# A change to a kernel

A Trainium2 kernel in Tile. Each change is traced through the code before it is run; then its result is given, and at the end why.

## The inputs

From the reference program:

~~~python
D_MODEL = 1024
BATCH = 1
SEQ = 512
DEPTH = 2
HEAD_DIM = 64
ROT_DIM = HEAD_DIM // 4
ROPE_THETA = 500000.0
Q_BLOCK = 128
EPS = 1e-6
NEG = -1e30
PLE_DIM = 256
DA_HEADS = 4
DA_QK = DA_HEADS * 2 * HEAD_DIM
DA_VDIM = 2 * HEAD_DIM
DA_WIDTH = DA_HEADS * DA_VDIM
DSA_HEADS = 8
DSA_WIDTH = DSA_HEADS * HEAD_DIM
IDX_HEADS = 8
IDX_DIM = 64
DSA_TOPK_MAX = 256
NSA_GROUPS = 2
NSA_HPG = 4
NSA_HEADS = NSA_GROUPS * NSA_HPG
NSA_WIDTH = NSA_HEADS * HEAD_DIM
KV_C = NSA_GROUPS * HEAD_DIM
CMP_LEN = 32
CMP_STRIDE = 16
CMP_HIDDEN = 128
SLC_BLOCK = 64
SLC_TOPN_MAX = 16
WINDOW = 512
FORCE_SCORE = 1e4
BRANCH_WIDTH = 512
N_BRANCH = 3
IN_SPLITS = (
    DA_QK, DA_QK, DA_WIDTH, BRANCH_WIDTH,
    DSA_WIDTH, HEAD_DIM, HEAD_DIM, BRANCH_WIDTH,
    IDX_HEADS * IDX_DIM, IDX_DIM, IDX_HEADS,
    NSA_WIDTH, KV_C, KV_C, KV_C, KV_C, KV_C, KV_C,
    BRANCH_WIDTH, NSA_HEADS * 3,
    N_BRANCH * D_MODEL,
)
N_IN = sum(IN_SPLITS)
kernel_name = "hybrid_diff_dsa_nsa_trunk"
def setup_inputs(seed: int = 0) -> dict:
    key = jax.random.key(seed)
    ks = jax.random.split(key, 20)
    def nrm(k, shape, scale):
        return jax.random.normal(k, shape, jnp.float32) * scale
    L, D = DEPTH, D_MODEL
    return {
        "x": nrm(ks[0], (BATCH, SEQ, D), 1.0),
        "p": nrm(ks[1], (DEPTH, BATCH, SEQ, PLE_DIM), 1.0),
        "positions": jnp.broadcast_to(jnp.arange(SEQ, dtype=jnp.int32)[None, :], (BATCH, SEQ)),
        "norm_g": 1.0 + nrm(ks[2], (L, D), 0.02),
        "w_in": nrm(ks[3], (L, D, N_IN), D ** -0.5),
        "diff_lambda": nrm(ks[4], (L, 4, HEAD_DIM), 0.1),
        "diff_subln_g": 1.0 + nrm(ks[5], (L, DA_VDIM), 0.02),
        "cmp_pe_k": nrm(ks[6], (L, CMP_LEN, HEAD_DIM), 0.1),
        "cmp_w1_k": nrm(ks[7], (L, CMP_LEN, HEAD_DIM, CMP_HIDDEN), (CMP_LEN * HEAD_DIM) ** -0.5),
        "cmp_w2_k": nrm(ks[8], (L, CMP_HIDDEN, HEAD_DIM), CMP_HIDDEN ** -0.5),
        "cmp_pe_v": nrm(ks[9], (L, CMP_LEN, HEAD_DIM), 0.1),
        "cmp_w1_v": nrm(ks[10], (L, CMP_LEN, HEAD_DIM, CMP_HIDDEN), (CMP_LEN * HEAD_DIM) ** -0.5),
        "cmp_w2_v": nrm(ks[11], (L, CMP_HIDDEN, HEAD_DIM), CMP_HIDDEN ** -0.5),
        "w_up": nrm(ks[12], (L, N_BRANCH, BRANCH_WIDTH, D), BRANCH_WIDTH ** -0.5),
        "w_out": nrm(ks[13], (L, D, D), D ** -0.5),
        "ple_norm_g": 1.0 + nrm(ks[14], (L, D), 0.02),
        "w_ple": nrm(ks[15], (L, PLE_DIM, D), PLE_DIM ** -0.5),
        "w_ple_gate": nrm(ks[16], (L, D, D), D ** -0.5),
        "final_norm_g": 1.0 + nrm(ks[17], (D,), 0.02),
    }
def setup_inputs(seed=0):
    import zlib
    import numpy as np
    out = dict(_drawn_inputs(seed))
    spreads = {}
    factors = {'norm_g': 3.873,
     'diff_subln_g': 8.0,
     'cmp_pe_k': 8.0,
     'cmp_w1_k': 3.009,
     'cmp_w2_k': 2.949,
     'cmp_pe_v': 5.053,
     'ple_norm_g': 117.28,
     'final_norm_g': 23.841}
    for name, (base, spread) in spreads.items():
        noise = np.random.default_rng([zlib.crc32(name.encode()), seed]).standard_normal(out[name].shape)
        drawn = base * np.exp(spread * noise) if base else spread * noise
        out[name] = __import__('jax').numpy.asarray(drawn.astype(out[name].dtype))
    for name, factor in factors.items():
        out[name] = (out[name] * factor).astype(out[name].dtype)
    return out
~~~

## The kernel

This version passes the check below. Parts that the changes do not touch are left out, as marked.

~~~python
import itertools
import math
import numpy as np
import concourse.bacc as bacc
import concourse.bass as bass
import concourse.tile as tile
from concourse import mybir
from concourse._compat import with_exitstack
from concourse.bass_utils import run_bass_kernel_spmd
F32 = mybir.dt.float32
F32R = mybir.dt.float32r
I32 = mybir.dt.int32
AF = mybir.ActivationFunctionType
ALU = mybir.AluOpType
AX = mybir.AxisListType
L, D, S, P = 2, 1024, 512, 128
KT, NQ = D // P, S // P
EPS = 1e-6
NEG = -1e30
USED = -3e38
NCMP, CW = 31, 32
ROUNDS = 16
NQB = 6
PV_LAG = 3
POOL_OUT = (2, 5)
A_TOPK = (0, 0, 1, 1)
C_TOPK = (0, 0, 1, 1)
NRAW = 4
NWS = 4
LO_V = 4
NKB = 10
THETA = 500000.0
SPLITS = (
    ("a_q", 512), ("a_k", 512), ("a_v", 512), ("a_g", 512),
    ("b_q", 512), ("b_k", 64), ("b_v", 64), ("b_g", 512),
    ("i_q", 512), ("i_k", 64), ("i_w", 8),
    ("c_q", 512), ("c_kc", 128), ("c_vc", 128), ("c_ks", 128), ("c_vs", 128),
    ("c_kw", 128), ("c_vw", 128), ("c_g", 512), ("c_bg", 24), ("merge", 3072),
)
OFF = {}
_o = 0
for _n, _w in SPLITS:
    OFF[_n] = (_o, _w)
    _o += _w
def _cols(name, lo=0, n=None):
    o, w = OFF[name]
    return np.arange(o + lo, o + lo + (w - lo if n is None else n))
CPERM = np.concatenate([np.arange((g * 4 + t) * 64, (g * 4 + t) * 64 + 64) for t in range(4) for g in range(2)])
def _feature_tiles():
    tiles = {}
    for t in range(4):
        tiles["IQ", t] = _cols("i_q", 128 * t, 128)
# ... lines 53 to 68 left out
FT = _feature_tiles()
UNIT = {k: i for i, k in enumerate(FT)}
# ... lines 71 to 78 left out
NU = len(UNIT)
TOKC = np.concatenate([_cols("i_w"), _cols("c_bg"), _cols("b_v"), _cols("c_vs"), _cols("c_vw")])
NTOK = len(TOKC)
SM = {}
# ... lines 83 to 87 left out
NSM = _o
CO = {}
# ... lines 90 to 93 left out
NCO = _o
SWAP = list(range(8, 16)) + list(range(8)) + list(range(16, 32))
def _parts(value, widths):
    out, rest = [], value
    for bits in widths:
        e = math.floor(math.log2(abs(rest)))
        q = 2.0 ** (e - bits + 1)
        part = math.floor(rest / q) * q
        out.append(float(part))
        rest -= part
    out.append(float(np.float32(rest)))
    return out
@with_exitstack
def trunk_kernel(ctx, tc, xT, pT, pos, freq, W, WK, small, con, out):
    nc = tc.nc
    V, G, A, T = nc.vector, nc.gpsimd, nc.scalar, nc.tensor
    PS = bass.MemoryType.PSUM
    Q_LO, ROPE_ADD, BR_LO = G, V, V
    cp = ctx.enter_context(tc.tile_pool(name="cp", bufs=1))
    lp = ctx.enter_context(tc.tile_pool(name="lp", bufs=1))
    bp = ctx.enter_context(tc.tile_pool(name="bp", bufs=8))
    wp = ctx.enter_context(tc.tile_pool(name="wp", bufs=2))
    sp = ctx.enter_context(tc.tile_pool(name="sp", bufs=4))
    pp = ctx.enter_context(tc.tile_pool(name="pp", bufs=3, space=PS))
    dp = ctx.enter_context(tc.tile_pool(name="dp", bufs=1, space=bass.MemoryType.DRAM))
    uid = [0]
    def nm(s):
        uid[0] += 1
        return "%s_%d" % (s, uid[0])
    def sb(tag, shape=(P, S), dt=F32, pool=None, bufs=None):
        return (pool or sp).tile(list(shape), dt, tag=tag, name=nm(tag), bufs=bufs)
    def ps(tag, bufs):
        return pp.tile([P, S], F32, tag=tag, name=nm(tag), bufs=bufs)
    def mm_ps():
        return ps("mm", 3)
    def at_ps():
        return ps("at", 5)
    sc_ps = tr_ps = pv_ps = at_ps
    def tmp(dt=F32):
        return sb("t", dt=dt, bufs=5)
    def f(t):
        return t.bitcast(F32)
    posi = cp.tile([P, NQ], I32, name="posi")
    nc.scalar.dma_start(posi, pos)
    inv = cp.tile([P, 8], F32, name="inv")
    nc.scalar.dma_start(inv, freq)
    consts = cp.tile([P, NCO], F32, name="consts")
    ident = consts[:, CO["ident"][0] : CO["ident"][1]]
    mask = consts[:, CO["mask"][0] : CO["mask"][1]]
    cmask = consts[:, CO["cmask"][0] : CO["cmask"][1]]
    valid = consts[:, CO["valid"][0] : CO["valid"][1]]
    ones = cp.tile([P, P], F32, name="ones")
    V.memset(ones, 1.0)
    def rsqrt(y, v, n):
        h = sb("ni", (P, n), I32, bufs=2)
        t = sb("nt", (P, n), bufs=2)
        V.tensor_scalar(h, v.bitcast(I32), 1, None, ALU.logical_shift_right)
        V.tensor_scalar(y.bitcast(I32), h, -1.0, 1597463007.0, ALU.mult, ALU.add)
        for _ in range(3):
            V.tensor_tensor(t, y, y, ALU.mult)
            V.scalar_tensor_tensor(t, t, -0.5, v, ALU.mult, ALU.mult)
            V.scalar_tensor_tensor(y, t, 1.5, y, ALU.add, ALU.mult)
    def square(sums, x):
        sq = tmp()
        A.activation(sq, x, AF.Square)
        sums["n"] = sums.get("n", 0) + 1
        if 1 < sums["n"] < KT:
            before = sums.get("acc", sums.get("last"))
            if "acc" not in sums:
                sums["acc"] = sb("g", bufs=3)
            V.tensor_tensor(sums["acc"], before, sq, ALU.add)
        sums["last"] = sq
    def rms_stats(sums):
        pst = tr_ps()
        for b in range(NQ):
            c = slice(b * P, (b + 1) * P)
            T.matmul(pst[:, b : b + 1], sums["acc"][:, c], ones[:, 0:1], start=True, stop=False)
            T.matmul(pst[:, b : b + 1], sums["last"][:, c], ones[:, 0:1], start=False, stop=True)
        ms = sb("ms", (P, NQ), bufs=2)
        V.tensor_scalar(ms, pst[:, 0:NQ], 1.0 / D, EPS, ALU.mult, ALU.add)
        rstd = sb("rstd", (P, NQ), bufs=2)
        rsqrt(rstd, ms, NQ)
        prb = tr_ps()
        dg = tmp()
        for b in range(NQ):
            V.tensor_scalar(dg[:, b * P : (b + 1) * P], ident, rstd[:, b : b + 1], None, ALU.mult)
        T.matmul(prb, ones, dg, start=True, stop=True)
        R = sb("R", bufs=1)
        A.copy(R, prb)
        return rstd, R, prb
    lo_turn = [0]
    def load_raw(src):
        raw = sb("raw", (P, S), pool=wp, bufs=NRAW)
        nc.sync.dma_start(raw[:, : src.shape[1]], src)
        return raw
    def weights(src, n):
        his, los = [], []
        step = S // n * n
        for c in range(0, src.shape[1], step):
            w = min(step, src.shape[1] - c)
            raw = load_raw(src[:, c : c + w])
            hi = sb("whi", (P, S), F32R, pool=wp, bufs=NWS)
            lo = sb("wlo", (P, S), F32R, pool=wp, bufs=NWS)
            A.copy(hi[:, :w], raw[:, :w])
            lo_turn[0] += 1
            eng = V if lo_turn[0] % LO_V == 0 else G
            eng.tensor_tensor(lo[:, :w], raw[:, :w], f(hi)[:, :w], ALU.subtract)
            his += [hi[:, k : k + n] for k in range(0, w, n)]
            los += [lo[:, k : k + n] for k in range(0, w, n)]
        return his, los
    posf = cp.tile([P, NQ], F32, name="posf")
    ang = cp.tile([P, NQ, 8], F32, name="ang")
    kk = cp.tile([P, NQ, 8], F32, name="kk")
    MAGIC = 12582912.0
    PI = 3.1415925
    sin8 = cp.tile([P, NQ, 8], F32, name="sin8")
    cos8 = cp.tile([P, NQ, 8], F32, name="cos8")
    nsin8 = cp.tile([P, NQ, 8], F32, name="nsin8")
    A.activation(sin8[:, 0, 0:1], ones[:, 0:1], AF.Sin)
    def angles():
        V.tensor_copy(posf, posi)
        V.tensor_tensor(ang, posf[:, :, None].to_broadcast([P, NQ, 8]),
                        inv[:, None, :].to_broadcast([P, NQ, 8]), ALU.mult)
        for period, widths in ((2 * math.pi * 4096, (7,) * 7), (2 * math.pi, (12, 12))):
            V.tensor_scalar(kk, ang, float(np.float32(1.0 / period)), None, ALU.mult)
            V.tensor_scalar(kk, kk, MAGIC, None, ALU.add)
            V.tensor_scalar(kk, kk, -MAGIC, None, ALU.add)
            for part in _parts(period, widths):
                V.scalar_tensor_tensor(ang, kk, -part, ang, ALU.mult, ALU.add)
        V.tensor_scalar(ang, ang, PI, -PI, ALU.min, ALU.max)
        A.activation(sin8, ang, AF.Sin)
        V.tensor_scalar(kk, ang, -1.0, None, ALU.mult)
        V.tensor_tensor(kk, kk, ang, ALU.max)
        V.tensor_scalar(kk, kk, -1.0, math.pi / 2, ALU.mult, ALU.add)
        A.activation(cos8, kk, AF.Sin)
        V.tensor_scalar(nsin8, sin8, -1.0, None, ALU.mult)
    base = []
    def rope_tables(R):
        scaled = []
        for name, fill, first, second in (("cosb", 1.0, cos8, cos8), ("sinb", 0.0, nsin8, sin8)):
            ex = tmp()
            exv = ex.rearrange("p (b h d) -> p b h d", b=NQ, h=2)
            G.memset(ex, fill)
            for h in range(2):
                V.tensor_copy(exv[:, :, h, 0:8], first)
                V.tensor_copy(exv[:, :, h, 8:16], second)
            pt = tr_ps()
            for b in range(NQ):
                T.transpose(pt[:, b * P : (b + 1) * P], ex[:, b * P : (b + 1) * P], ident)
            tb = tmp()
            A.copy(tb, pt)
            dt = dp.tile([P, S], F32, name=name)
            nc.scalar.dma_start(dt, tb)
            base.append(dt)
            scaled.append(sb(name, bufs=1))
            V.tensor_tensor(scaled[-1], pt, R, ALU.mult)
        return scaled
    sums = {}
    for l in range(L):
        sm = lp.tile([P, NSM], F32, tag="small", name=nm("small"))
        nc.scalar.dma_start(sm, small[l])
        def par(name, a=0, n=None):
            s0, s1 = SM[name]
            return sm[:, s0 + a : (s1 if n is None else s0 + a + n)]
        have = {}
        if l == 0:
            have["w"] = weights(W[l, UNIT["IKBK", 0]], P)
            xs = []
            for d in range(KT):
                t = sb("X", pool=bp)
                nc.sync.dma_start(t, xT[:, d, :])
                xs.append(t)
            nc.scalar.dma_start(consts, con)
            resid = [xT[:, d, :] for d in range(KT)]
        else:
            resid = []
            for d in range(KT):
                t = dp.tile([P, S], F32, name="res%d" % d)
                nc.scalar.dma_start(t, xs[d])
                resid.append(t)
        def scaled_split(xs, gname):
            his, los = [], []
            for d in range(KT):
                hi = sb("HI", dt=F32R, pool=bp)
                lo = sb("LO", dt=F32R, pool=bp)
                g = par(gname, d, 1)
                A.activation(hi, xs[d], AF.Copy, scale=g)
                V.scalar_tensor_tensor(lo, xs[d], g, f(hi), ALU.mult, ALU.subtract)
                his.append(hi)
                los.append(lo)
            return his, los
        HI, LO = scaled_split(xs, "ng")
        if l == 0:
            angles()
        def tok_product(pieces, n, evac, banks):
            banks = [bank() for bank in banks]
            for q in range(4):
                hi, lo = weights(pieces[q], n)
                for b in range(NQ):
                    c = slice(b * P, (b + 1) * P)
                    for k in range(2):
                        kt = 2 * q + k
                        T.matmul(banks[b][:, :n], HI[kt][:, c], hi[k], start=kt == 0, stop=False)
                        T.matmul(banks[b][:, :n], LO[kt][:, c], hi[k], start=False, stop=False)
                        T.matmul(banks[b][:, :n], HI[kt][:, c], lo[k], start=False, stop=kt == KT - 1)
                        yield 3 * n / 2400.0
            for b in range(NQ):
                evac(b, banks[b])
        def statistics():
            if l == 0:
                for t in xs:
                    square(sums, t)
            rstd, R, _ = rms_stats(sums)
            if l == 0:
                Cr, Sr = rope_tables(R)
            else:
                Cr, Sr = sb("cosb", bufs=1), sb("sinb", bufs=1)
                for t, b in ((Cr, base[0]), (Sr, base[1])):
                    nc.scalar.dma_start(t, b)
                    V.tensor_tensor(t, t, R, ALU.mult)
            rhalf = sb("rhalf", (P, NQ), bufs=1)
            V.tensor_scalar(rhalf, rstd, 0.5, None, ALU.mult)
            have.update(rstd=rstd, R=R, Cr=Cr, Sr=Sr, rhalf=rhalf)
        iw = sb("iw", (P, NQ, 8), bufs=1)
        gate = sb("gate", (P, NQ, 24), bufs=1)
        BV = [sb("BV%d" % b, (P, 3, 64), F32R, bufs=1) for b in range(NQ)]
        VS = [sb("VS%d" % b, (P, 4, 64), F32R, bufs=1) for b in range(NQ)]
        VW = [sb("VW%d" % b, (P, 4, 64), F32R, bufs=1) for b in range(NQ)]
        def evac_tok(b, bank):
            r, rhalf = have["rstd"][:, b : b + 1], have["rhalf"]
            V.tensor_scalar(iw[:, b, :], bank[:, 0:8], r, 8.0 ** -0.5 * 64.0 ** -0.5, ALU.mult, ALU.mult)
            A.activation(gate[:, b, :], bank[:, 8:32], AF.Tanh, scale=rhalf[:, b : b + 1])
            A.activation(BV[b][:, 0, :], bank[:, 32:96], AF.Copy, scale=r)
            V.tensor_copy(BV[b][:, 2, :], f(BV[b])[:, 0, :])
            V.scalar_tensor_tensor(BV[b][:, 1, :], bank[:, 32:96], r, f(BV[b])[:, 0, :], ALU.mult, ALU.subtract)
            for dst, c in ((VS[b], 96), (VW[b], 224)):
                src = bank[:, c : c + 128].rearrange("p (g d) -> p g d", g=2)
                A.activation(dst[:, 0:4:3, :], src, AF.Copy, scale=r)
                V.scalar_tensor_tensor(dst[:, 1:3, :], src, r, f(dst)[:, 0:4:3, :], ALU.mult, ALU.subtract)
        def product(dst, wh, wl, xh, xl):
            n = len(wh)
            for k in range(n):
                T.matmul(dst, wh[k], xh[k], start=k == 0, stop=False)
                T.matmul(dst, wh[k], xl[k], start=False, stop=False)
                T.matmul(dst, wl[k], xh[k], start=False, stop=k == n - 1)
                yield 0.65
        def proj(key, xh=None, xl=None):
            hi, lo = have.pop("w", None) or weights(W[l, UNIT[key]], P)
            p = mm_ps()
            yield from product(p, hi, lo, xh or HI, xl or LO)
            return p
        def result(gen):
            while True:
                try:
                    next(gen)
                except StopIteration as e:
                    return e.value
        def rope(p):
            z, sh = tmp(), tmp()
            V.stream_shuffle(sh, p, SWAP)
            V.tensor_tensor(z, p, Cr, ALU.mult)
            G.tensor_tensor(sh, sh, Sr, ALU.mult)
            ROPE_ADD.tensor_tensor(z, z, sh, ALU.add)
            return z
        def split(z, tag, bufs, scale=1.0, eng=V):
            hi, lo = sb(tag, dt=F32R, bufs=bufs), sb(tag, dt=F32R, bufs=bufs)
            if scale == 1.0:
                A.copy(hi, z)
                eng.tensor_tensor(lo, z, f(hi), ALU.subtract)
            else:
                A.activation(hi, z, AF.Copy, scale=scale)
                V.scalar_tensor_tensor(lo, z, scale, f(hi), ALU.mult, ALU.subtract)
            return hi, lo
        def stacks(z):
            e, o = sb("Q", dt=F32R, bufs=NQB), sb("Q", dt=F32R, bufs=NQB)
            A.copy(e[0:64], z[0:64])
            A.copy(o[64:128], z[64:128])
            Q_LO.tensor_tensor(e[64:128], z[0:64], f(e)[0:64], ALU.subtract)
            Q_LO.tensor_tensor(o[0:64], z[64:128], f(o)[64:128], ALU.subtract)
            return e, o
        def dup(z, r, scale):
            h, w = sb("K", dt=F32R, bufs=NKB), sb("K", dt=F32R, bufs=NKB)
            a, b = (slice(0, 64), slice(64, 128)) if r == 0 else (slice(64, 128), slice(0, 64))
            A.activation(h[a], z[a], AF.Copy, scale=scale)
            A.activation(h[b], z[a], AF.Copy, scale=scale)
            V.scalar_tensor_tensor(w[a], z[a], scale, f(h)[a], ALU.mult, ALU.subtract)
            G.tensor_scalar(w[b], f(w)[a], 1.0, 0.0, ALU.mult, ALU.add)
            return h, w
        def qk(dst, q, k, i):
            n = P * (i + 1)
            c = slice(i * P, (i + 1) * P)
            T.matmul(dst[:, :n], q[:, c], k[0][:, :n], start=True, stop=False)
            T.matmul(dst[:, :n], q[:, c], k[1][:, :n], start=False, stop=True)
        POFF = [0, 128, 384, 768]
        QK_US = [0.22, 0.22, 0.33, 0.44]
        TR_US = [0.44, 0.33, 0.22, 0.11]
        def causal(i):
            return mask[:, 384 - i * P : 512]
        def softmax_parts(pt, i, sc, m, st):
            n = P * (i + 1)
            blk = pt[:, POFF[i] : POFF[i] + n]
            mn = sb("mx", (P, 1), bufs=8)
            have["reduced"] = V.tensor_tensor_reduce(blk, sc[:, :n], m, 1.0, -NEG, ALU.add, ALU.min, mn)
            A.activation(blk, blk, AF.Exp, bias=mn, scale=-1.0, accum_out=st[:, i : i + 1])
        def fold(o, pvb, r):
            a, b = (slice(0, 64), slice(64, 128)) if r == 0 else (slice(64, 128), slice(0, 64))
            t = tmp()
            A.copy(t[a], pvb[b])
            V.tensor_tensor(o[a], pvb[a], t[a], ALU.add)
        def branch_tile(o):
            h, w = sb("BRh", dt=F32R, bufs=5), sb("BRl", dt=F32R, bufs=5)
            A.copy(h, o)
            BR_LO.tensor_tensor(w, o, f(h), ALU.subtract)
            return h, w
        first = [result(proj(key)) for key in (("IKBK", 0), ("IQ", 0))]
        statistics()
        rstd, R, Cr, Sr = (have[k] for k in ("rstd", "R", "Cr", "Sr"))
# ... lines 411 to 414 left out
        lsum = sb("lsum", (P, 2), bufs=1)
        V.tensor_reduce(lsum, lpr.rearrange("p (a d) -> p a d", a=2), AX.X, ALU.add)
        A.activation(lsum, lsum, AF.Exp)
        nlam = sb("nlam", (P, 1), bufs=1)
# ... lines 419 to 421 left out
        V.tensor_scalar(sub, par("sub"), 1.0 - lam_init, None, ALU.mult)
        def silu_gate(key):
            p = yield from proj(key)
            z, th = tmp(), tmp()
            V.tensor_tensor(z, p, R, ALU.mult)
            A.activation(th, z, AF.Tanh, scale=0.5)
            g = sb("g", bufs=3)
            V.scalar_tensor_tensor(g, th, 1.0, z, ALU.add, ALU.mult)
            have[key] = g
        def stacked(key):
            p = yield from proj(key)
            have[key] = stacks(rope(p))
        def keys(key, one, two):
            p = yield from proj(key)
            z = rope(p)
            have[one] = dup(z, 0, -0.125)
            have[two] = dup(z, 1, -0.125)
        def c_query(t):
# ... lines 440 to 462 left out
            have["pc", t] = pc
        def compressed(key, pe):
            p = yield from proj((key, 0))
            kv = tmp()
            V.tensor_tensor(kv, p, R, ALU.mult)
            bl = sb("P", (P, 1280), bufs=3)
# ... lines 469 to 477 left out
            have[key, 0] = blv
        def compressed2(key, unit):
            blv = have[key, 0]
            ph = mm_ps()
# ... lines 482 to 499 left out
        def compressed_k():
            hk = have["KC", 1]
            pk = mm_ps()
            T.matmul(pk[:, : 2 * NCMP], par("w2k"), hk[:, : 2 * NCMP], start=True, stop=True)
            KCb = sb("KCb", (P, 64), bufs=1)
            G.memset(KCb, 0.0)
            for g in range(2):
                rows = slice(64 * g, 64 * g + 64)
                V.tensor_copy(KCb[rows, g * CW : g * CW + NCMP], pk[rows, g * NCMP : (g + 1) * NCMP])
            have["KCb"] = KCb
            yield 0.3
# ... lines 511 to 530 left out
        def merge(n, d):
            p = yield from proj(("M%d" % n, d))
            th = tmp()
            V.tensor_tensor(th, p, R, ALU.mult)
            A.activation(th, th, AF.Tanh, scale=0.5)
            if ("raw", d) in have:
                del have["raw", d]
                V.scalar_tensor_tensor(y[d], th, 1.0, y[d], ALU.add, ALU.mult)
            else:
                ths[n, d] = th
# ... lines 541 to 556 left out
        def merge_up(n, d2):
            yield from merge(n, 2 * d2)
            yield from merge(n, 2 * d2 + 1)
            yield from rise(n, d2)
        acc = sb("acc", (P, 1152), bufs=1)
        AOFF = [None, 0, 256, 640]
        def index_scores(t):
            for r in range(2):
                h = 2 * t + r
                for i in range(1, NQ):
# ... lines 567 to 569 left out
                    rl = tmp()
                    A.activation(rl[:, :n], sc[:, :n], AF.Relu)
                    a = acc[:, AOFF[i] : AOFF[i] + n]
                    V.scalar_tensor_tensor(a, rl[:, :n], iw[:, i, h : h + 1], causal(i) if h == 0 else a,
                                           ALU.mult, ALU.subtract if h == 0 else ALU.add)
                    yield QK_US[i]
        selm = [acc[:, AOFF[i] : AOFF[i] + P * (i + 1)] for i in range(1, NQ)]
        def topk():
            for _ in range(ROUNDS):
                for a in selm:
                    m8 = sb("m8", (P, 8), bufs=3)
                    V.max(m8, a)
                    V.match_replace(a, m8, a, USED)
                    yield
            for a in selm:
                V.tensor_scalar(a, a, -2e38, -NEG, ALU.is_gt, ALU.mult)
                yield
        chain = topk()
        def background(n):
            with tc.issue_after(have["reduced"].ins):
                for _ in range(n):
                    next(chain, None)
        tails = []
        def finish():
            for _ in range(len(tails)):
                yield from tails.pop(0)()
        def attend_a(h):
            pts, sts = [], []
            for c in range(2):
                pt = sb("P", (P, 1280), bufs=3)
                st = sb("st", (P, NQ), bufs=4)
                for i in range(NQ):
                    sc = sc_ps()
                    qk(sc, have["AQ", h][c], have["AK", h, c], i)
                    softmax_parts(pt, i, sc, causal(i), st)
                    background(A_TOPK[i])
                    yield QK_US[i]
                pts.append(pt)
                sts.append(st)
                yield from finish()
            rr, cf = sb("rr", (P, 2, NQ), bufs=2), sb("cf", (P, NQ), bufs=2)
# ... lines 611 to 622 left out
                def put():
                    i, at = held.pop(0)
                    for j in range(i + 1):
                        T.matmul(po[:, i * P : (i + 1) * P], at[:, j * P : (j + 1) * P],
                                 AV[j][:, h * P : (h + 1) * P], start=j == 0, stop=j == i)
                    return 0.22 * (i + 1)
# ... lines 629 to 654 left out
                def turn():
                    tr = tr_ps()
                    for i in range(NQ):
                        c = slice(i * P, (i + 1) * P)
                        T.transpose(tr[:, c], on[:, c], ident)
                    V.scalar_tensor_tensor(on, tr, sub, have["AG", h], ALU.mult, ALU.mult)
                    have["BR0", h] = branch_tile(on)
                    yield 0.5
# ... lines 663 to 665 left out
            pt = sb("P", (P, 1280), bufs=3)
# ... lines 667 to 684 left out
            def put():
                j, c, h, w = held.pop(0)
                T.matmul(pvb[:, c], vt[j], h[:, c], start=first and j == 0, stop=False)
                T.matmul(pvb[:, c], vt[j], w[:, c], start=False, stop=last and j == NQ - 1)
                return 2 * TR_US[j]
# ... lines 690 to 703 left out
        def attend(heads, gate_key, br_key):
            o = sb("o", bufs=2)
            flat = []
            for r, (maps, before) in enumerate(heads):
                box = {}
                for m, mp in enumerate(maps):
                    flat.append((r, box, mp, m == 0, m == len(maps) - 1, before))
            def weigh_one(pt, r, box, mp, first, last, before):
                if first:
                    box["pv"] = pv_ps()
                    if before is not None:
                        before(box["pv"])
                yield from weigh(pt, mp[4], box["pv"], first and before is None, last)
                if last:
                    fold(o, box["pv"], r)
            def close():
                G.tensor_tensor(o, o, have[gate_key], ALU.mult)
                have[br_key] = branch_tile(o)
            for r, box, mp, first, last, before in flat:
                pt = yield from softmax(*mp[:4])
                yield from finish()
                def tail(a=(pt, r, box, mp, first, last, before), final=(r == 1 and last)):
                    yield from weigh_one(*a)
                    if final:
                        close()
# ... lines 729 to 732 left out
        def vtile(X, r):
            return [X[j][:, r : r + 2, :].rearrange("p a d -> p (a d)") for j in range(NQ)]
        def attend_b(t):
            heads = [([(have["BQ", t][r], have["BK"], masks_b, None, vtile(BV, r))], None) for r in range(2)]
            yield from attend(heads, ("BG", t), ("BR1", t))
# ... lines 738 to 748 left out
                def before(pvb, g=g):
                    vz = have["VCz"][:, g].rearrange("p a d -> p (a d)")
                    T.matmul(pvb, vz, ch, start=True, stop=False)
# ... lines 752 to 756 left out
        def run(*gens):
            for g in gens:
                for _ in g:
                    pass
        def weave(att, att_us, dense, dense_us):
            gens = [att, itertools.chain(*dense)]
            done, total, live = [0.0, 0.0], [att_us, dense_us], [True, True]
            while any(live):
                k = 0 if live[0] and (not live[1] or done[0] / total[0] <= done[1] / total[1]) else 1
                try:
                    done[k] += next(gens[k])
                except StopIteration:
                    live[k] = False
        U = 5.2
# ... lines 771 to 776 left out
        AV = [sb("X", pool=bp) for _ in range(NQ)]
# ... lines 778 to 793 left out
        def gate_c(t):
            return silu_gate(("CG", t))
        def query_b(t):
            return stacked(("BQ", t))
        def gate_b(t):
            return silu_gate(("BG", t))
# ... lines 800 to 804 left out
        for _ in chain:
# ... lines 806 to 814 left out
        YH, YL = [], []
        for d in range(KT):
            h, w = sb("HI", dt=F32R, pool=bp), sb("LO", dt=F32R, pool=bp)
            A.copy(h, y[d])
            V.tensor_tensor(w, y[d], f(h), ALU.subtract)
            YH.append(h)
            YL.append(w)
        xs, sums = [], {}
        for d in range(KT):
            p = result(proj(("WO", d), YH, YL))
            t = sb("X", pool=bp)
            nc.scalar.dma_start(t, resid[d])
            V.scalar_tensor_tensor(t, p, 0.25, t, ALU.mult, ALU.add)
            xs.append(t)
            square(sums, t)
        PH, PL = [], []
        for k in range(2):
            raw = sb("K", bufs=NKB)
            nc.scalar.dma_start(raw, pT[l, :, k, :])
            h, w = split(raw, "K", NKB)
            PH.append(h)
            PL.append(w)
        ple = []
        for u in range(2):
            hi, lo = weights(W[l, UNIT["PL", u]], P)
            for dd in range(4):
                p = mm_ps()
                run(product(p, hi[2 * dd : 2 * dd + 2], lo[2 * dd : 2 * dd + 2], PH, PL))
                t = sb("Q", bufs=NQB) if len(ple) < NQB else sb("o", bufs=2)
                A.copy(t, p)
                ple.append(t)
        GH, GL = scaled_split(xs, "pg")
        for d in range(KT):
# ... lines 848 to 852 left out
            V.tensor_tensor(th, p, R2, ALU.mult)
            A.activation(th, th, AF.Tanh, scale=0.5)
            V.scalar_tensor_tensor(th, th, 1.0, ple[d], ALU.add, ALU.mult)
            V.scalar_tensor_tensor(xs[d], th, 0.5, xs[d], ALU.mult, ALU.add)
            square(sums, xs[d])
    _, R, prb = rms_stats(sums)
    for d in range(KT):
        if d in POOL_OUT:
            t = sb("K", bufs=NKB)
            A.activation(t, xs[d], AF.Copy, scale=par("fg", d, 1))
            G.tensor_tensor(t, t, R, ALU.mult)
        else:
            t = tmp()
            V.scalar_tensor_tensor(t, xs[d], par("fg", d, 1), prb, ALU.mult, ALU.mult)
        nc.sync.dma_start(out[d], t)
def _tiles(m):
    k, n = m.shape
    return m.reshape(k // P, P, n // P, P).transpose(2, 1, 0, 3).reshape(n // P, P, k)
def _arrange(x, p, positions, norm_g, w_in, diff_lambda, diff_subln_g,
             cmp_pe_k, cmp_w1_k, cmp_w2_k, cmp_pe_v, cmp_w1_v, cmp_w2_v,
             w_up, w_out, ple_norm_g, w_ple, w_ple_gate, final_norm_g):
    W = np.empty((L, NU, P, 1024), np.float32)
    WK = np.empty((L, 4, P, 2 * NTOK), np.float32)
    small = np.empty((L, P, NSM), np.float32)
    for l in range(L):
        for key, c in FT.items():
            W[l, UNIT[key]] = _tiles(w_in[l][:, c])[0]
        av = w_in[l][:, _cols("a_v")].reshape(4, 2, P, 512)
        tk = w_in[l][:, TOKC].reshape(4, 2, P, NTOK)
        for q in range(4):
            W[l, UNIT["AV", q]] = av[q].transpose(1, 0, 2).reshape(P, 1024)
            WK[l, q] = tk[q].transpose(1, 0, 2).reshape(P, 2 * NTOK)
        for n in range(3):
            up = w_up[l, n]
# ... lines 887 to 898 left out
        for nm, w1 in (("C1K", cmp_w1_k), ("C1V", cmp_w1_v)):
# ... lines 900 to 902 left out
        def put(name, v):
            small[l, :, SM[name][0] : SM[name][1]] = v
# ... lines 905 to 913 left out
    con = np.zeros((P, NCO), np.float32)
    q = np.arange(P)[:, None]
    def putc(name, v):
        con[:, CO[name][0] : CO[name][1]] = v
    putc("ident", np.eye(P, dtype=np.float32))
    putc("mask", np.where(np.arange(512)[None, :] - 384 <= q, 0.0, -NEG))
    freq = np.empty((P, 8), np.float32)
# ... lines 921 to 937 left out
def kernel(**inputs):
    arrays = _arrange(**{k: np.asarray(v) for k, v in inputs.items()})
    nc = bacc.Bacc("TRN2", target_bir_lowering=False, num_devices=1)
    aps = [nc.dram_tensor(k, v.shape, mybir.dt.from_np(v.dtype), kind="ExternalInput").ap() for k, v in arrays.items()]
    out = nc.dram_tensor("out", (KT, P, S), F32, kind="ExternalOutput").ap()
    with tile.TileContext(nc) as tc:
        trunk_kernel(tc, *aps, out)
    r = run_bass_kernel_spmd(nc, [arrays], core_ids=[0])
    o = np.asarray(r.results[0]["out"]).reshape(D, S)
    return np.ascontiguousarray(o.T).reshape(1, S, D)
~~~

## The check

Each version is built for the chip and then run in the instruction-level simulator with its race detector on. The run must end, and the outputs must be finite and agree with the reference within bounds. A version can fail by a data race, a semaphore race, a deadlock, NaN or inf, wrong values, a read of memory that it has not written, or a refusal by the build. The simulator fills memory that was never written with NaN and refuses most reads of bytes that still belong to an earlier tile. Tile gives a tile its slot at its first write; tiles of one tag take their slots in the order in which the code first writes them, while other ready work may be reordered; a deadlock over slots is found when the kernel is built.

## Change 1, to the kernel above

~~~diff
--- before.py
+++ after.py
@@ -27,7 +27,6 @@
 C_TOPK = (0, 0, 1, 1)
 NRAW = 4
 NWS = 4
-LO_V = 4
 NKB = 10
 THETA = 500000.0
 SPLITS = (
@@ -103,10 +102,283 @@
         rest -= part
     out.append(float(np.float32(rest)))
     return out
+class View:
+    __slots__ = ("tile", "steps", "cells")
+    def __init__(self, tile, steps, cells):
+        self.tile, self.steps, self.cells = tile, steps, cells
+    @property
+    def shape(self):
+        return self.cells.shape
+    def __getitem__(self, key):
+        return View(self.tile, self.steps + (("getitem", key, None),), self.cells[key])
+    def rearrange(self, pattern, **sizes):
+        return View(self.tile, self.steps + (("rearrange", pattern, sizes),),
+                    _rearranged(self.cells, pattern, sizes))
+    def bitcast(self, dt):
+        return View(self.tile, self.steps + (("bitcast", dt, None),), self.cells)
+    def to_broadcast(self, shape):
+        return View(self.tile, self.steps + (("broadcast", shape, None),), np.broadcast_to(self.cells, shape))
+    def box(self):
+        a, b = int(self.cells[(0,) * self.cells.ndim]), int(self.cells[(-1,) * self.cells.ndim])
+        w = self.tile.width
+        return a // w, b // w, a % w, b % w
+    def columns(self):
+        n = 1
+        for c in self.cells.shape[1:]:
+            n *= c
+        return n
+    def put_down(self):
+        x = self.tile.put_down()
+        for kind, a, b in self.steps:
+            if kind == "getitem":
+                x = x[a]
+            elif kind == "rearrange":
+                x = x.rearrange(a, **b)
+            elif kind == "bitcast":
+                x = x.bitcast(a)
+            else:
+                x = x.to_broadcast(a)
+        return x
+def _axes(text):
+    out, group = [], None
+    for w in text.replace("(", " ( ").replace(")", " ) ").split():
+        if w == "(":
+            group = []
+        elif w == ")":
+            out.append(group)
+            group = None
+        elif group is not None:
+            group.append(w)
+        else:
+            out.append([w])
+    return out
+def _rearranged(cells, pattern, sizes):
+    left, right = [_axes(t) for t in pattern.split("->")]
+    sizes = dict(sizes)
+    flat = []
+    for group, n in zip(left, cells.shape):
+        known = 1
+        for a in group:
+            known *= sizes.get(a, 1)
+        for a in group:
+            if a not in sizes:
+                sizes[a] = n // known
+        flat += group
+    x = cells.reshape([sizes[a] for a in flat])
+    x = x.transpose([flat.index(a) for g in right for a in g])
+    out = []
+    for g in right:
+        n = 1
+        for a in g:
+            n *= sizes[a]
+        out.append(n)
+    return x.reshape(out)
+_CELLS = {}
+class Plan:
+    class Tile:
+        __slots__ = ("pool", "shape", "dt", "name", "ring", "uses", "end", "slot", "real", "width",
+                     "writes", "reads", "space", "opened")
+        def put_down(self):
+            if self.real is None:
+                if self.space == "dram":
+                    self.real = self.pool.tile(list(self.shape), self.dt, name=self.name)
+                else:
+                    self.real = self.pool.tile(list(self.shape), self.dt, tag="%s%d" % (self.ring, self.slot),
+                                               name=self.name, bufs=1)
+            return self.real
+    class Op:
+        __slots__ = ("engines", "call", "args", "kw", "ins", "outs", "us", "after", "left", "next",
+                     "ready", "rank", "opens", "tiles", "start", "lag", "engine", "seq")
+    class Engine:
+        def __init__(self, plan, names):
+            self.plan, self.names = plan, names
+        def __getattr__(self, call):
+            return lambda *args, **kw: self.plan.add(self.names, call, args, kw)
+    def __init__(self, tc):
+        self.nc, self.tc = tc.nc, tc
+        self.ops, self.rings, self.size = [], {}, {}
+        self.shift = 0
+        self.sine = None
+    def engine(self, *names):
+        return Plan.Engine(self, names)
+    def tile(self, pool, shape, dt, name, ring, bufs, space="sbuf"):
+        t = Plan.Tile()
+        t.pool, t.shape, t.dt, t.name, t.ring, t.space = pool, tuple(shape), dt, name, ring, space
+        t.uses, t.end, t.slot, t.real, t.opened = 0, 0.0, None, None, False
+        t.writes, t.reads = [], []
+        t.width = 1
+        for c in t.shape[1:]:
+            t.width *= c
+        if space != "dram":
+            self.size[ring] = max(bufs, self.size.get(ring, 0))
+            self.rings.setdefault(ring, []).append(t)
+        if t.shape not in _CELLS:
+            _CELLS[t.shape] = np.arange(t.shape[0] * t.width, dtype=np.int32).reshape(t.shape)
+        return View(t, (), _CELLS[t.shape])
+    def add(self, names, call, args, kw):
+        op = Plan.Op()
+        op.engines, op.call, op.args, op.kw = names, call, args, kw
+        outs = [args[0]]
+        if call == "tensor_tensor_reduce":
+            outs.append(args[-1])
+        if kw.get("accum_out") is not None:
+            outs.append(kw["accum_out"])
+        op.outs = [x for x in outs if isinstance(x, View)]
+        op.ins = [x for x in list(args[1:]) + list(kw.values())
+                  if isinstance(x, View) and not any(x is o for o in outs[1:])]
+        op.seq = len(self.ops)
+        op.rank = op.seq + self.shift
+        op.next, op.opens, op.ready, op.start = [], [], 0.0, None
+        op.after = set()
+        op.us, op.lag = self.cost(names[0], op)
+        for x in op.ins:
+            box = x.box()
+            for b, w in x.tile.writes:
+                if self.meet(b, box):
+                    op.after.add(w)
+        for x in op.outs:
+            box, t = x.box(), x.tile
+            for line in (t.writes, t.reads):
+                for b, w in line:
+                    if self.meet(b, box):
+                        op.after.add(w)
+        for x in op.ins:
+            x.tile.reads.append((x.box(), op))
+        for x in op.outs:
+            box, t = x.box(), x.tile
+            if not t.opened:
+                t.opened = True
+                if t.space != "dram":
+                    op.opens.append(t)
+            t.writes = [(b, w) for b, w in t.writes if not self.within(b, box)] + [(box, op)]
+            t.reads = [(b, w) for b, w in t.reads if not self.within(b, box) or w is op]
+        func = next((a for a in args if isinstance(a, AF)), None)
+        if func == AF.Sin:
+            self.sine = op
+        elif func in (AF.Exp, AF.Tanh) and self.sine is not None:
+            op.after.add(self.sine)
+        op.after.discard(op)
+        op.tiles = {id(x.tile): x.tile for x in op.ins + op.outs}
+        for t in op.tiles.values():
+            t.uses += 1
+        op.left = len(op.after)
+        for a in op.after:
+            a.next.append(op)
+        self.ops.append(op)
+        return op
+    @staticmethod
+    def meet(a, b):
+        return a[0] <= b[1] and b[0] <= a[1] and a[2] <= b[3] and b[2] <= a[3]
+    @staticmethod
+    def within(a, b):
+        return b[0] <= a[0] and a[1] <= b[1] and b[2] <= a[2] and a[3] <= b[3]
+    def cost(self, engine, op):
+        if op.call == "dma_start":
+            return 0.65, 2.4
+        n = max(x.columns() for x in op.ins + op.outs)
+        psum = any(x.tile.space == "psum" for x in op.ins + op.outs)
+        if engine == "tensor":
+            if op.call == "transpose":
+                return 0.109, 0.25
+            n = op.outs[0].columns()
+            if op.ins[0].tile.dt == F32R:
+                return max(0.112, 0.0135 + 0.000418 * n), 0.25
+            return 2 * max(0.112, 0.0135 + n / 1200.0), 0.25
+        if engine == "vector":
+            us = 0.15 + n / 960.0
+            if n >= 128 and not psum and len(op.ins) > 1:
+                us *= 1.25
+            if op.call == "tensor_tensor_reduce":
+                us += 0.08
+            if op.call == "match_replace":
+                us += 0.08
+            return us, 0.08
+        if engine == "scalar":
+            if op.call == "copy":
+                us = 0.16 + 0.00084 * n + (0.0 if psum else 0.03)
+            else:
+                us = 0.30 + 0.00080 * n
+            if op.kw.get("accum_out") is not None:
+                us += 0.19
+            return us, 0.08
+        if op.call == "tensor_tensor":
+            return 0.08 + 0.00248 * n, 0.08
+        return 0.1 + 0.00115 * n, 0.08
+    def put_down(self):
+        names = ("tensor", "vector", "scalar", "gpsimd", "sync")
+        free = dict.fromkeys(names, 0.0)
+        can = {e: [] for e in names}
+        slots = {r: [(0.0, k) for k in range(self.size[r])] for r in self.rings}
+        line = {r: list(t) for r, t in self.rings.items()}
+        opener = {}
+        for op in self.ops:
+            for t in op.opens:
+                opener[id(t)] = op
+        given = set()
+        entered = set()
+        def enter(op):
+            if op.left == 0 and op.seq not in entered and all(id(t) in given for t in op.opens):
+                entered.add(op.seq)
+                for e in op.engines:
+                    can[e].append(op)
+        def give(ring):
+            while line[ring] and slots[ring]:
+                t = line[ring].pop(0)
+                at, k = min(slots[ring])
+                slots[ring].remove((at, k))
+                t.slot = k
+                given.add(id(t))
+                op = opener.get(id(t))
+                if op is not None:
+                    op.ready = max(op.ready, at)
+                    enter(op)
+        for r in line:
+            give(r)
+        for op in self.ops:
+            enter(op)
+        done = 0
+        while done < len(self.ops):
+            best = None
+            for e in names:
+                pick = None
+                for op in can[e]:
+                    at = max(free[e], op.ready)
+                    if pick is None or (at, op.rank) < (pick[0], pick[1].rank):
+                        pick = (at, op)
+                if pick and (best is None or pick[0] < best[0]):
+                    best = (pick[0], e, pick[1])
+            if best is None:
+                raise RuntimeError("the plan is stuck")
+            at, e, op = best
+            us, lag = (op.us, op.lag) if e == op.engines[0] else self.cost(e, op)
+            op.engine, op.start = e, at
+            free[e] = at + us
+            for x in op.engines:
+                can[x].remove(op)
+            done += 1
+            end = at + us + lag
+            for o in op.next:
+                o.ready = max(o.ready, at + us if o.engines == (e,) and op.call != "dma_start" else end)
+                o.left -= 1
+                enter(o)
+            for t in op.tiles.values():
+                t.uses -= 1
+                t.end = max(t.end, end)
+                if t.uses == 0 and t.space != "dram":
+                    slots[t.ring].append((t.end, t.slot))
+                    give(t.ring)
+        E = mybir.EngineType
+        with self.tc.manual_schedule(engines={E.PE, E.DVE, E.Activation, E.Pool, E.SP}):
+            for op in sorted(self.ops, key=lambda o: (o.start, o.seq)):
+                real = [a.put_down() if isinstance(a, View) else a for a in op.args]
+                kw = {k: a.put_down() if isinstance(a, View) else a for k, a in op.kw.items()}
+                getattr(getattr(self.nc, op.engine), op.call)(*real, **kw)
 @with_exitstack
 def trunk_kernel(ctx, tc, xT, pT, pos, freq, W, WK, small, con, out):
     nc = tc.nc
-    V, G, A, T = nc.vector, nc.gpsimd, nc.scalar, nc.tensor
+    plan = Plan(tc)
+    V, G, A, T, SY = [plan.engine(e) for e in ("vector", "gpsimd", "scalar", "tensor", "sync")]
+    VG = plan.engine("gpsimd", "vector")
     PS = bass.MemoryType.PSUM
     Q_LO, ROPE_ADD, BR_LO = G, V, V
     cp = ctx.enter_context(tc.tile_pool(name="cp", bufs=1))
@@ -121,9 +393,14 @@
         uid[0] += 1
         return "%s_%d" % (s, uid[0])
     def sb(tag, shape=(P, S), dt=F32, pool=None, bufs=None):
-        return (pool or sp).tile(list(shape), dt, tag=tag, name=nm(tag), bufs=bufs)
+        bufs = bufs or {id(bp): 8, id(wp): 2}.get(id(pool), 4)
+        return plan.tile(pool or sp, shape, dt, nm(tag), tag, bufs)
     def ps(tag, bufs):
-        return pp.tile([P, S], F32, tag=tag, name=nm(tag), bufs=bufs)
+        return plan.tile(pp, (P, S), F32, nm(tag), tag, bufs, "psum")
+    def const(name, shape, dt=F32):
+        return plan.tile(cp, shape, dt, nm(name), name, 1)
+    def dram(name):
+        return plan.tile(dp, (P, S), F32, nm(name), name, 1, "dram")
     def mm_ps():
         return ps("mm", 3)
     def at_ps():
@@ -133,16 +410,16 @@
         return sb("t", dt=dt, bufs=5)
     def f(t):
         return t.bitcast(F32)
-    posi = cp.tile([P, NQ], I32, name="posi")
-    nc.scalar.dma_start(posi, pos)
-    inv = cp.tile([P, 8], F32, name="inv")
-    nc.scalar.dma_start(inv, freq)
-    consts = cp.tile([P, NCO], F32, name="consts")
+    posi = const("posi", [P, NQ], I32)
+    A.dma_start(posi, pos)
+    inv = const("inv", [P, 8], F32)
+    A.dma_start(inv, freq)
+    consts = const("consts", [P, NCO], F32)
     ident = consts[:, CO["ident"][0] : CO["ident"][1]]
     mask = consts[:, CO["mask"][0] : CO["mask"][1]]
     cmask = consts[:, CO["cmask"][0] : CO["cmask"][1]]
     valid = consts[:, CO["valid"][0] : CO["valid"][1]]
-    ones = cp.tile([P, P], F32, name="ones")
+    ones = const("ones", [P, P], F32)
     V.memset(ones, 1.0)
     def rsqrt(y, v, n):
         h = sb("ni", (P, n), I32, bufs=2)
@@ -181,10 +458,9 @@
         R = sb("R", bufs=1)
         A.copy(R, prb)
         return rstd, R, prb
-    lo_turn = [0]
     def load_raw(src):
         raw = sb("raw", (P, S), pool=wp, bufs=NRAW)
-        nc.sync.dma_start(raw[:, : src.shape[1]], src)
+        SY.dma_start(raw[:, : src.shape[1]], src)
         return raw
     def weights(src, n):
         his, los = [], []
@@ -195,20 +471,18 @@
             hi = sb("whi", (P, S), F32R, pool=wp, bufs=NWS)
             lo = sb("wlo", (P, S), F32R, pool=wp, bufs=NWS)
             A.copy(hi[:, :w], raw[:, :w])
-            lo_turn[0] += 1
-            eng = V if lo_turn[0] % LO_V == 0 else G
-            eng.tensor_tensor(lo[:, :w], raw[:, :w], f(hi)[:, :w], ALU.subtract)
+            VG.tensor_tensor(lo[:, :w], raw[:, :w], f(hi)[:, :w], ALU.subtract)
             his += [hi[:, k : k + n] for k in range(0, w, n)]
             los += [lo[:, k : k + n] for k in range(0, w, n)]
         return his, los
-    posf = cp.tile([P, NQ], F32, name="posf")
-    ang = cp.tile([P, NQ, 8], F32, name="ang")
-    kk = cp.tile([P, NQ, 8], F32, name="kk")
+    posf = const("posf", [P, NQ], F32)
+    ang = const("ang", [P, NQ, 8], F32)
+    kk = const("kk", [P, NQ, 8], F32)
     MAGIC = 12582912.0
     PI = 3.1415925
-    sin8 = cp.tile([P, NQ, 8], F32, name="sin8")
-    cos8 = cp.tile([P, NQ, 8], F32, name="cos8")
-    nsin8 = cp.tile([P, NQ, 8], F32, name="nsin8")
+    sin8 = const("sin8", [P, NQ, 8], F32)
+    cos8 = const("cos8", [P, NQ, 8], F32)
+    nsin8 = const("nsin8", [P, NQ, 8], F32)
     A.activation(sin8[:, 0, 0:1], ones[:, 0:1], AF.Sin)
     def angles():
         V.tensor_copy(posf, posi)
@@ -242,16 +516,16 @@
                 T.transpose(pt[:, b * P : (b + 1) * P], ex[:, b * P : (b + 1) * P], ident)
             tb = tmp()
             A.copy(tb, pt)
-            dt = dp.tile([P, S], F32, name=name)
-            nc.scalar.dma_start(dt, tb)
+            dt = dram(name)
+            A.dma_start(dt, tb)
             base.append(dt)
             scaled.append(sb(name, bufs=1))
             V.tensor_tensor(scaled[-1], pt, R, ALU.mult)
         return scaled
     sums = {}
     for l in range(L):
-        sm = lp.tile([P, NSM], F32, tag="small", name=nm("small"))
-        nc.scalar.dma_start(sm, small[l])
+        sm = plan.tile(lp, (P, NSM), F32, nm("small"), "small", 1)
+        A.dma_start(sm, small[l])
         def par(name, a=0, n=None):
             s0, s1 = SM[name]
             return sm[:, s0 + a : (s1 if n is None else s0 + a + n)]
@@ -261,15 +535,15 @@
             xs = []
             for d in range(KT):
                 t = sb("X", pool=bp)
-                nc.sync.dma_start(t, xT[:, d, :])
+                SY.dma_start(t, xT[:, d, :])
                 xs.append(t)
-            nc.scalar.dma_start(consts, con)
+            A.dma_start(consts, con)
             resid = [xT[:, d, :] for d in range(KT)]
         else:
             resid = []
             for d in range(KT):
-                t = dp.tile([P, S], F32, name="res%d" % d)
-                nc.scalar.dma_start(t, xs[d])
+                t = dram("res%d" % d)
+                A.dma_start(t, xs[d])
                 resid.append(t)
         def scaled_split(xs, gname):
             his, los = [], []
@@ -309,7 +583,7 @@
             else:
                 Cr, Sr = sb("cosb", bufs=1), sb("sinb", bufs=1)
                 for t, b in ((Cr, base[0]), (Sr, base[1])):
-                    nc.scalar.dma_start(t, b)
+                    A.dma_start(t, b)
                     V.tensor_tensor(t, t, R, ALU.mult)
             rhalf = sb("rhalf", (P, NQ), bufs=1)
             V.tensor_scalar(rhalf, rstd, 0.5, None, ALU.mult)
@@ -393,7 +667,7 @@
             n = P * (i + 1)
             blk = pt[:, POFF[i] : POFF[i] + n]
             mn = sb("mx", (P, 1), bufs=8)
-            have["reduced"] = V.tensor_tensor_reduce(blk, sc[:, :n], m, 1.0, -NEG, ALU.add, ALU.min, mn)
+            V.tensor_tensor_reduce(blk, sc[:, :n], m, 1.0, -NEG, ALU.add, ALU.min, mn)
             A.activation(blk, blk, AF.Exp, bias=mn, scale=-1.0, accum_out=st[:, i : i + 1])
         def fold(o, pvb, r):
             a, b = (slice(0, 64), slice(64, 128)) if r == 0 else (slice(64, 128), slice(0, 64))
@@ -586,9 +860,10 @@
                 yield
         chain = topk()
         def background(n):
-            with tc.issue_after(have["reduced"].ins):
-                for _ in range(n):
-                    next(chain, None)
+            plan.shift = 400
+            for _ in range(n):
+                next(chain, None)
+            plan.shift = 0
         tails = []
         def finish():
             for _ in range(len(tails)):
@@ -823,14 +1098,14 @@
         for d in range(KT):
             p = result(proj(("WO", d), YH, YL))
             t = sb("X", pool=bp)
-            nc.scalar.dma_start(t, resid[d])
+            A.dma_start(t, resid[d])
             V.scalar_tensor_tensor(t, p, 0.25, t, ALU.mult, ALU.add)
             xs.append(t)
             square(sums, t)
         PH, PL = [], []
         for k in range(2):
             raw = sb("K", bufs=NKB)
-            nc.scalar.dma_start(raw, pT[l, :, k, :])
+            A.dma_start(raw, pT[l, :, k, :])
             h, w = split(raw, "K", NKB)
             PH.append(h)
             PL.append(w)
@@ -864,7 +1139,8 @@
         else:
             t = tmp()
             V.scalar_tensor_tensor(t, xs[d], par("fg", d, 1), prb, ALU.mult, ALU.mult)
-        nc.sync.dma_start(out[d], t)
+        SY.dma_start(out[d], t)
+    plan.put_down()
 def _tiles(m):
     k, n = m.shape
     return m.reshape(k // P, P, n // P, P).transpose(2, 1, 0, 3).reshape(n // P, P, k)
~~~

### Trace

1. Hunks in order.
- `LO_V` and `lo_turn` go. The engine of the `lo` subtraction in `weights` becomes `VG`, which is gpsimd or vector.
- `View`, `_axes`, `_rearranged`, `Plan` are added: operations are recorded, ordered by simulated time, then emitted under `tc.manual_schedule`.
- `V, G, A, T, SY` become recorders. `sb`, `ps`, `const`, `dram` return `View`s. Tags become ring name plus slot number, with `bufs=1`.
- The direct `nc.*.dma_start` calls become `A.` or `SY.`. `small` uses the plan.
- `have["reduced"]` and `issue_after` go; `background` raises `plan.shift` by 400 instead.
- `plan.put_down()` ends the kernel.

2. Are operands classified correctly? `add` takes `args[0]` as output, `args[-1]` for `tensor_tensor_reduce` (`mn`, last positional), and `accum_out`. Everything else that is a `View` is an input, except the extra outputs. In `V.tensor_tensor_reduce(blk, sc[:, :n], m, 1.0, -NEG, ALU.add, ALU.min, mn)` the outputs are `blk` and `mn`, the inputs `sc` and `m`. The following `A.activation(blk, blk, AF.Exp, bias=mn, ..., accum_out=st[...])` reads `blk` and `mn`, because `bias` is found through `kw.values()`. `V.match_replace(a, m8, a, USED)` writes and reads `a`. `SY.dma_start(out[d], t)` has no `View` output and one input, `t`. An accumulating matmul is a write meeting the previous write of the same box, so the chain stays in order.

3. Do boxes miss an overlap? `box` takes the first and last cell: partitions by `// w`, columns by `% w`. For `VS[b]` of shape (128,4,64), w=256. `dst[:, 0:4:3, :]` gives columns 0 to 255, and `dst[:, 1:3, :]` gives 64 to 191. The second write meets the first and waits. The stride makes the box too wide, never too narrow. Transposing axes keeps the first cell least and the last greatest. Half-partition slices such as `e[0:64]` and `e[64:128]` give rows 0–63 and 64–127, rightly disjoint. A broadcast of `posf[:, :, None]` keeps columns 0 to 3.

4. Can pruning lose an edge? `t.writes` drops an old write only if it lies within the new box. Such a write meets the new one, so it is already in `op.after`; order is kept transitively. Reads are dropped likewise, except the operation's own. An in-place operation finds itself only through reads appended after the search, and `op.after.discard(op)` stands as well. For `acc`, round 1's `max` reads, `match_replace` writes, round 2's `max` waits on it; rounds 2 to 16 repeat this.

5. Is the emitted list topological? A successor's `ready` is at least `at + us`, and `us` is positive in every branch of `cost`. The sort key `(o.start, o.seq)` therefore places every predecessor first. On one engine, `free[e] = at + us` makes starts distinct. New candidates never precede the current time, since `best` is the least start.

6. Can a slot be taken while its old tile still has readers? `t.uses` counts operations through `op.tiles`, one per operation and tile, and falls when each is scheduled. Only at zero is `(t.end, t.slot)` returned, and the new opener gets `op.ready = max(op.ready, at)`. Example ring `raw`, `NRAW = 4`: loads 0–3 take slots 0–3; load 4 gets a slot only after both `A.copy` and the `VG` subtraction of an earlier load; the final load goes the same way. In emission, the earlier tile's readers all come first, so a `bufs=1` tag gives its slot to the next tile without a cycle.

7. Can the plan stick? It gives slots in `tile()` order rather than first-write order, so early creation is the danger. In `rope`, `z, sh = tmp(), tmp()` is written as `sh` then `z`, two of five `t` slots. `o = sb("o", bufs=2)` is created at the start of `attend`, opened in a tail and last used in the final tail, which `finish` runs after the next attend's first softmax; two are alive then, and two exist. `m8` has three slots and is created and written at once. `tok_product` creates four banks together out of eight, and its first trip writes all four. Bodies such as `attend_a`, `c_query` and `weigh` are partly left out; nothing printed shows a ring filled by unopened tiles.

8. Do names and space collide? PSUM becomes `mm0`–`mm2` and `at0`–`at4`, eight tags of one bank (512 fp32 = 2 KiB), which the Trainium skill gives as the whole eight banks per partition. Per-slot tags take the largest tile in that slot, at most the former `bufs` times the ring maximum, so SBUF does not grow. `rings` is keyed without the pool; printed `cp` names (`posi`, `ang`, `sin8`) differ from `sb` tags. `BV1` becomes `BV10`, and no ring `BV` with ten slots is printed. DRAM tiles carry unique `nm` names with no tag, as distinct names did before, so `cosb` and `sinb` stay apart.

9. Is `VG` legal? The operands are `lo`, `raw` and `hi`, all SBUF, so the rule that GpSimd cannot touch PSUM is not met with. Its two inputs start at partition 0, so the Trainium skill's VectorE hang for two SBUF inputs in different quadrants does not arise here.

10. Who writes what is read? `consts` is recorded as a DMA before `angles`, `rms_stats` and the masks; its views carry the same tile, so all its readers get that edge. `base[0]` and `base[1]` are written in layer 0 and read in layer 1 as DRAM views with dependencies. `resid` in layer 0 is an external input; in layer 1 it is recorded before `WO` reads it. `sm` of layer 1 waits for the last use of layer 0's, and `par("fg")` reads the layer 1 tile.

11. What replaces `issue_after`? That was a NoSync ordering edge; `plan.shift = 400` alters only `rank`. Data edges of `topk` come from `acc` and `m8`, and the rest is drained by `for _ in chain:`. The reader of the mask cannot pass it, through step 4. The `AF.Sin` edge only groups activation sets.

12. Weighing: the riskiest new access is a slot's reuse under a `bufs=1` tag, closed by `if t.uses == 0` with `op.ready = max(op.ready, at)`. The remaining doubt is a stuck ring in left-out lines, and the behaviour of `manual_schedule`. No printed line yields a race, wrong order or illegal operand, so the forecast is a pass.

Verdict before the run: it passes the check (chance of passing: 82 in 100).

### Result

The version deadlocked.

~~~text
DeadlockException: Deadlock detected!
Tile K_584_2405 (needed by I-2406, InstActivation from kernel.py::375) is waiting for a slot of tag 'K0' of pool 'sp' (bufs=1); all of that tag's slots are held by K_495_2062.
Tile raw_713_2489 (needed by I-2490, InstDMACopy from kernel.py::375) is waiting for a slot of tag 'raw2' of pool 'wp' (bufs=1); all of that tag's slots are held by raw_636_2288.
If the tiles on a line above must be live at the same time, raise bufs= for their tag or give some of them another tag.
  line 1219, in kernel: with tile.TileContext(nc) as tc:
~~~

## Trying a fix

The message says an activation, I-2406, needs K_584_2405 in slot K0 while K_495_2062 holds it; the DMA I-2490 for raw_713_2489 waits on raw_636_2288, likely because a reader queued behind. `add` puts a tile in `op.opens` only for its first recorded write, and `enter` tests `given` only for those. `dup` writes `h[a]`, then `h[b]`: disjoint boxes, hence no edge. Once `z` is ready, `h[b]` enters while `h[a]` still waits for the slot, and its earlier start puts it before the old tile's last use. Emission then reuses K0 with `bufs=1` too soon. The faulty line is `t.opened = True`, which forgets the opener. Every later write needs an edge from the opener; added in `add`, this also covers the partial writes in `stacks`, `fold`, `rms_stats` and `softmax_parts`.

~~~diff
--- before.py
+++ after.py
@@ -247,6 +247,8 @@
         for x in op.outs:
             box, t = x.box(), x.tile
-            if not t.opened:
-                t.opened = True
+            if t.opened:
+                op.after.add(t.opened)
+            else:
+                t.opened = op
                 if t.space != "dram":
                     op.opens.append(t)
~~~

Each later write now waits for the opener, which starts only after the slot's old uses; each reader follows some write. So sorting by start puts all of a slot's old accesses first. The new edges run from earlier recorded operations to later ones, so they form no cycle, and tile counts and space do not change. A changed order could expose a stuck ring or a second fault in left-out lines, but the cause fits the message closely, so a pass is likelier. Chance of passing: 77 in 100.

The patched version stopped with an error in the simulator.

~~~text
RuntimeError: I-7735: start=True matmul into at_2038_7733 clears the has_written bits of its PSUM bank on partitions 0-127 while an accumulation group is still open there (no stop=True yet): that group's next start=False matmul would overwrite its partial sums instead of accumulating
~~~

### A second try, on top of the first

The deadlock is gone; the simulator now shows a second fault, which it had hidden. I-7735 opens a group in `at_2038_7733` while another is open in its bank. `rms_stats` fits, though the message names no line: each column of `pst` takes a start matmul on `sums["acc"]` and a stop matmul on `sums["last"]`. Besides the edge from the opener, `add` draws edges for these matmuls only where boxes meet, so column 1 has none to column 0's stop matmul. The accumulated sum is ready before the last square, so `put_down` can emit the second start matmul before the first stop. The line is `if self.meet(b, box):` on outputs: the Trainium skill's PSUM page has a start clear the whole bank's bits. Accumulation groups in one bank and the same quadrants, each begun with a start, therefore must not interleave; recorded order for the TensorE operations on one PSUM tile keeps them apart. Chaining them through `t.opened` supplies it, also for `po` in `put`, `weigh` and the transposes.

~~~diff
--- before.py
+++ after.py
@@ -253,4 +253,6 @@
                 if t.space != "dram":
                     op.opens.append(t)
+            if names == ("tensor",):
+                t.opened = op
             t.writes = [(b, w) for b, w in t.writes if not self.within(b, box)] + [(box, op)]
             t.reads = [(b, w) for b, w in t.reads if not self.within(b, box) or w is op]
~~~

Every TensorE write now follows the previous one into its tile, and through the chain the opener. The printed code closes each column's group before it starts the next in that tile, so no start finds an open group. The edges again run forward in recorded order: no cycle, no added space. Left-out lines may interleave groups, or a later fault may show, since the run had not reached its comparison of values. Still, a pass is likelier. Chance of passing: 80 in 100.

The patched version passed the check.

The deadlock and the open-group error are both gone, and the values agree with the reference; the patched version was not run on a chip. The two patches together cure both faults in the planned order. That `I-7735` belongs to `rms_stats` is inferred, since the message names no line. It gives up some freedom: later writes follow the opener, though only the slot is needed, and even transposes into one PSUM tile keep recorded order. The second try says that the printed code closes each column's group before it starts the next. That holds for `rms_stats`, but the printed `put` of `weigh` does not work that way: it sets `start` only at `first and j == 0` and `stop` only at `last and j == NQ - 1`. Which columns `c` names is in left-out lines, so the grouping there rests partly on them.

## Why change 1 failed

Every access to a tile, not only its first recorded write, has to come after the last use of the slot's previous tile. This follows from the code and the check's slot rule. Before the change, Tile ordered the writes itself and `K` was one tag with ten slots.

TensorE groups in one bank and the same quadrants may not interleave when each begins with `start=True`, even in different columns, by the zero-region rule. The kernel passed under Tile's own schedule.

On a chip. The build stops while the instructions are being ordered, so no program exists and nothing reaches a chip.

The trace in hindsight. Step 6 went wrong. It checked release through `t.uses`, saw `op.ready = max(op.ready, at)` for the opener, and concluded "the earlier tile's readers all come first". That assumes every other operation on the new tile follows the opener. Step 3 had already found half-partition slices "rightly disjoint", so without an edge. Putting the two `h` writes of `dup` through `enter` shows the second entering with an empty `op.opens`. The example used, ring `raw`, has one write per tile and could not show it. Step 12 repeats the error in calling slot reuse "closed". Its claim that no printed line yields a wrong order is false as well: `dup` refutes it for slots, and the column groups of `rms_stats` refute it for the PSUM bank.

Step 5 proved the order for data edges only, not for slots. Step 7 looked for a planner that sticks, but here the planner finished and its emitted order deadlocked.

Step 2 considered only matmuls with the same box, and step 3 asked only whether boxes miss an overlap of cells. Neither asked what a start matmul does to the rest of its bank. The simulator stopped at that open group, so no wrong values were seen; in the patched version the TensorE chain through `t.opened` orders the groups.

To carry over. When a change replaces the slot scheduler with a planned order, check that every operation on a tile, not only its first recorded write, waits for the slot; try it on a tile written in disjoint parts. Check also that accumulation groups in one PSUM bank and the same quadrants, each begun with `start=True`, do not interleave even when their columns are disjoint.
